# A change to a kernel

A Trainium2 kernel in raw Bass. Each change is traced through the code before it is run; then its result is given, and at the end why.

## The inputs

From the reference program:

~~~python
D_MODEL = 1024
BATCH = 1
SEQ = 512
DEPTH = 1
HGRN_HEADS = 8
HGRN_DK = 128
HGRN_DV = 128
HGRN_WIDTH = HGRN_HEADS * HGRN_DK
HGRN_CHUNK = 64
CONV_CH = D_MODEL // 2
CONV_WIDTH = 31
N_EXPERTS = 16
N_GROUPS = 4
EXPERTS_PER_GROUP = N_EXPERTS // N_GROUPS
TOP_K = 2
EXPERT_FF = 512
IN_COLS = 4 * HGRN_WIDTH + 2 * CONV_CH + 2 * D_MODEL
EPS = 1e-6
kernel_name = "hgrn2_conformer_gated_moe_adaln"
_drawn_inputs = setup_inputs
def setup_inputs(seed: int = 0) -> dict:
    key = jax.random.key(seed)
    ks = jax.random.split(key, 24)
    f32 = jnp.float32
    def nrm(k, shape, scale):
        return jax.random.normal(k, shape, f32) * scale
    H_DV = HGRN_HEADS * HGRN_DV
    return {
        "x": nrm(ks[0], (BATCH, SEQ, D_MODEL), 1.0),
        "c": nrm(ks[1], (BATCH, D_MODEL), 1.0),
        "w_ada": nrm(ks[2], (DEPTH, D_MODEL, 6 * D_MODEL), 0.5 * D_MODEL ** -0.5),
        "b_ada": nrm(ks[3], (DEPTH, 6 * D_MODEL), 0.02),
        "norm_mix_g": 1.0 + nrm(ks[4], (DEPTH, D_MODEL), 0.02),
        "w_in": nrm(ks[5], (DEPTH, D_MODEL, IN_COLS), D_MODEL ** -0.5),
        "hgrn_lb_logits": nrm(ks[6], (DEPTH, HGRN_WIDTH), 0.5),
        "hgrn_onorm_g": 1.0 + nrm(ks[7], (DEPTH, HGRN_HEADS, HGRN_DV), 0.02),
        "w_o_hgrn": nrm(ks[8], (DEPTH, H_DV, D_MODEL), H_DV ** -0.5),
        "conv_w": nrm(ks[9], (DEPTH, CONV_WIDTH, CONV_CH), CONV_WIDTH ** -0.5),
        "conv_b": nrm(ks[10], (DEPTH, CONV_CH), 0.02),
        "conv_ln_g": 1.0 + nrm(ks[11], (DEPTH, CONV_CH), 0.02),
        "conv_ln_b": nrm(ks[12], (DEPTH, CONV_CH), 0.02),
        "w_o_conv": nrm(ks[13], (DEPTH, CONV_CH, D_MODEL), CONV_CH ** -0.5),
        "w_out": nrm(ks[14], (DEPTH, D_MODEL, D_MODEL), D_MODEL ** -0.5),
        "norm_ffn_g": 1.0 + nrm(ks[15], (DEPTH, D_MODEL), 0.02),
        "w_router": nrm(ks[16], (D_MODEL, N_EXPERTS), D_MODEL ** -0.5),
        "router_bias": nrm(ks[17], (N_EXPERTS,), 0.01),
        "w_gate_e": nrm(ks[18], (DEPTH, N_EXPERTS, D_MODEL, EXPERT_FF), D_MODEL ** -0.5),
        "w_up_e": nrm(ks[19], (DEPTH, N_EXPERTS, D_MODEL, EXPERT_FF), D_MODEL ** -0.5),
        "w_down_e": nrm(ks[20], (DEPTH, N_EXPERTS, EXPERT_FF, D_MODEL), EXPERT_FF ** -0.5),
        "final_norm_g": 1.0 + nrm(ks[21], (D_MODEL,), 0.02),
    }
def setup_inputs(seed=0):
    import zlib
    import numpy as np
    out = dict(_drawn_inputs(seed))
    spreads = {}
    factors = {'norm_mix_g': 4.899,
     'hgrn_onorm_g': 22.958,
     'conv_b': 34.136,
     'conv_ln_g': 51.424,
     'conv_ln_b': 64.0,
     'final_norm_g': 7.608,
     'norm_ffn_g': 8.0,
     'router_bias': 8.0}
    for name, (base, spread) in spreads.items():
        noise = np.random.default_rng([zlib.crc32(name.encode()), seed]).standard_normal(out[name].shape)
        drawn = base * np.exp(spread * noise) if base else spread * noise
        out[name] = __import__('jax').numpy.asarray(drawn.astype(out[name].dtype))
    for name, factor in factors.items():
        out[name] = (out[name] * factor).astype(out[name].dtype)
    return out
~~~

## The kernel

This version passes the check below. Parts that the changes do not touch are left out, as marked.

~~~python
from contextlib import ExitStack
import concourse.bass as bass
from concourse import mybir
import numpy as np
F32 = mybir.dt.float32
F32R = mybir.dt.float32r
I32 = mybir.dt.int32
ACT = mybir.ActivationFunctionType
ALU = mybir.AluOpType
AX = mybir.AxisListType
P = 128
T = 512
D = 1024
KT = D // P
TT = T // P
QH = 4
DK = 128
QSCALE = DK ** -0.5
CC = 512
CT = CC // P
CW = 31
PADW = CW - 1
NE = 16
FF = 512
EPS = 1e-6
CHW = 256
NUNIT = QH * TT
NLEV = 7
NJ = 24
NPAIR = 2 * T
PADIDX = 1 << 14
C_C, C_BADA, C_GMIX, C_LB, C_ON = 0, 8, 24, 32, 40
C_CW, C_CB, C_LG, C_LB2, C_WR = 48, 48 + CT * CW, 52 + CT * CW, 56 + CT * CW, 60 + CT * CW
C_ALL = C_WR + KT * NE
K_ID, K_ONE, K_MD, K_MC, K_MV, K_TRI, K_IO = 0, 128, 256, 384, 512, 640, 768
K_W4, K_VAL = K_IO + P, K_IO + P + 4
K_ALL = K_VAL + 2 * TT
ADA_DVE = (4, 1, 2, 3, 7)
# ... lines 39 to 51 left out
def trunk_kernel(nc, xT, x, cols, consts, masks, w_ada, b_ada_row, w_in, w_o_hgrn, w_o_conv,
# ... lines 53 to 65 left out
    with ctx:
# ... lines 67 to 69 left out
        def region(name, nbytes):
            placed[name] = top[0]
            top[0] += (nbytes + 63) // 64 * 64
            assert top[0] <= nc.sbuf_usable_end, (name, top[0])
        def at(name, where, shape, dt=F32, plus=0):
            return nc.alloc_sbuf_tensor_at(name, shape, dt, offset=placed[where] + plus)
# ... lines 76 to 118 left out
        rows = at("rows", "ON0", [P, 4, D])
        x2_t = at("x2_t", "Q", [P, TT, D])
# ... lines 121 to 124 left out
        con_t = at("con_t", "CONST", [P, K_ALL])
# ... lines 126 to 133 left out
        nst = at("nst", "SMALL", [P, 8], F32, 256)
        wsel = at("wsel", "SMALL", [P, 2, TT], F32, 288)
        jobs_i = at("jobs_i", "SMALL", [P, NJ + 8], I32, 320)
        nsq = at("nsq", "SMALL", [P, TT, 4], F32, 448)
        idx_s = at("idx_s", "SMALL", [P, NJ], I32, 512)
        idx_g = at("idx_g", "SMALL", [P, NJ], I32, 608)
# ... lines 140 to 150 left out
        y_sb = at("y_sb", "F", [P, D], F32, 4096)
        he_hi = at("he_hi", "F", [P, KT * P], F32R, 8192)
        he_lo = at("he_lo", "F", [P, KT * P], F32R, 12288)
        sg_t = at("sg_t", "TOT", [P, FF])
        a_t = at("a_t", "TOT", [P, FF], F32, 2048)
        ae_hi = at("ae_hi", "TOT", [P, 4 * P], F32R, 4096)
        ae_lo = at("ae_lo", "TOT", [P, 4 * P], F32R, 6144)
        gfin = at("gfin", "TMP", [P, D])
        fin = [at("fin0", "HT", [P, 2, D]), at("fin1", "HT", [P, 2, D], F32, 8192),
               at("fin2", "HT", [P, 2, D], F32, 16384), at("fin3", "HT", [P, 2, D], F32, 24576)]
        fsq = at("fsq", "ST", [P, D])
        fsq2 = at("fsq2", "ST", [P, D], F32, 4096)
        rt = at("rt", "ST", [P, 32, TT * NE])
        slot1 = at("slot1", "ST", [P, 2 * TT, P])
        job1 = at("job1", "ST", [P, 2 * TT, NJ], F32, 4 * 28 * TT * NE)
        proj = ctx.enter_context(nc.psum_tensor("proj", [P, 2, 512], F32))
        pp = ctx.enter_context(nc.psum_tensor("pp", [P, 1024], F32))
        ha = ctx.enter_context(nc.psum_tensor("ha", [P, 4, 512], F32))
        ident = con_t[:, K_ID:K_ID + P]
        ones = con_t[:, K_ONE:K_ONE + P]
        mean_d = con_t[:, K_MD:K_MD + P]
# ... lines 172 to 174 left out
        sem = lambda name: ctx.enter_context(nc.semaphore(name))
# ... lines 176 to 238 left out
        s_x2d = sem("x2_done")
# ... lines 240 to 256 left out
        s_ig = sem("gather_indices_done")
# ... lines 258 to 276 left out
        s_y = sem("y_evacuated")
        s_yc = sem("scatter_index_copied")
        s_sp = [sem(f"spacer{i}_set") for i in range(2)]
        s_ys = sem("y_scattered")
        s_fl = [sem(f"final_loaded{i}") for i in range(TT)]
        s_gl = sem("final_gain_loaded")
        s_f1 = sem("final_first_added")
        s_f2 = sem("final_second_added")
        s_fr = sem("final_root_inverted")
        s_fo = sem("final_done")
        s_fa = sem("final_act")
        s_out = sem("out_written")
        block = ctx.enter_context(nc.Block())
        def evacuated(eng, s):
            eng.wait_ge(s_free[s % 2], s // 2 + 1)
        def tile_ready(eng, s):
            eng.wait_ge(s_tile, s + 1)
        last_step = {n: s for s, (_, _, n, _) in enumerate(steps)}
        def chunk_used(eng, n):
            eng.wait_ge(s_tile, last_step[n] + 1)
        def tblk(ap, m, half):
            return ap.rearrange("p (b two m) -> p b two m", two=2, m=m)[:, :, half, :]
        def flat(t):
            return t[:, :, :].rearrange("p h t -> p (h t)") if len(t.shape) == 3 else t[:, :]
        SLOT = {}
        def place(step, what):
            SLOT.setdefault(step, []).append(what)
# ... lines 304 to 311 left out
        O_NORM, O_SPLIT = {}, {}
# ... lines 313 to 318 left out
        POOL_SPLITS = [steps[at_step[z]][2] + 1 for z in (("q", 4), ("q", 6), ("gb", 6))]
# ... lines 320 to 328 left out
        ADA_AT = [52, 54, 55] + [q for q in range(at_step[("ga", 0)], at_step[("ya", 7)] + 1) if q % 4 != 3]
# ... lines 330 to 334 left out
        def chunk_source(n):
            kind, i = chunks[n]
            win = w_in[0].rearrange("(k p) n -> p k n", p=P)
            o = {"q": 0, "fz": 1024, "iv": 2048, "og": 3072, "ca": 4096, "cb": 4608,
                 "ga": 5120, "gb": 6144}
            if kind in o:
                return win[:, :, o[kind] + CHW * i:o[kind] + CHW * (i + 1)]
            if kind == "yb":
                return w_o_conv[0].rearrange("(k p) n -> p k n", p=P)[:, :, 512 * i:512 * (i + 1)]
            w = w_o_hgrn if kind == "ya" else w_out
            return w[0].rearrange("(k p) n -> p k n", p=P)[:, :, CHW * i:CHW * (i + 1)]
        def chunk_view(ap, n):
            return ap[:, n % 2, :].rearrange("p (k n) -> p k n", k=4 if chunks[n][0] == "yb" else 8)
        def expert_view(ap, c):
            return ap[:, :].rearrange("p (k n) -> p k n", k=2 if c >= 4 else 4)
        def expert_load(eng, e, c, part=None):
            w, kk = (w_gate, 4) if c < 2 else (w_up, 4) if c < 4 else (w_down, 2)
            src = w[0].rearrange("e (k p) n -> p e k n", p=P)[:, bass.ds(e, 1), kk * (c % 2):kk * (c % 2) + kk, :]
            dst = e_raw[c][:, :].rearrange("p (o k n) -> p o k n", o=1, k=kk)
            if part:
                dst, src = dst[:, :, 0:1, 0:part], src[:, :, 0:1, 0:part]
            eng.dma_start(dst, src).then_inc(s_er[c], 16)
        NCH = len(chunks)
        @block.sync
        def _(sp):
            sp.dma_start(cols_t[:, :], cols).then_inc(s_par, 16)
            sp.dma_start(con_t[:, :], consts).then_inc(s_par, 16)
            sp.dma_start(xt_t[:, :, :], xT.rearrange("(k p) t -> p k t", p=P)).then_inc(s_xt, 16)
            wa = w_ada[0].rearrange("(k p) n -> p k n", p=P)
            for i in (0, 4, 1, 5, 2, 6, 3, 7):
                sp.dma_start(ada_w[i][:, :, :], wa[:, :, CHW * i:CHW * (i + 1)]).then_inc(s_ada[i], 16)
            for n in range(NCH):
# ... lines 367 to 377 left out
                if chunks[n] == ("wo", 0):
                    chunk_used(sp, n - 1)
                    sp.dma_start(x2_t[:, :, :], x.rearrange("(a p) d -> p a d", p=P)).then_inc(s_x, 16)
            sp.wait_ge(s_lo, NCH)
            sp.wait_ge(s_aa, 16 * 8)
            for c in range(3):
                expert_load(sp, 0, c)
            for tt in range(TT):
                sp.wait_ge(s_h2, tt + 1)
                sp.dma_start(h2_dram[P * tt:P * (tt + 1), :], h2_t[:, tt, :]).then_inc(s_h2w, 16)
            expert_load(sp, 0, 3)
            sp.wait_ge(s_n2, 1)
            sp.dma_start(gfin[:, :], g_final.broadcast_to([P, D])).then_inc(s_gl, 16)
            sp.wait_ge(s_lg, 1)
            expert_load(sp, 0, 4)
            sp.wait_ge(s_jb, 1)
            sp.wait_ge(s_ig, 1)
            expert_load(sp, 0, 5)
            sp.wait_ge(s_g, 16)
            e1 = sp.value_load(jobs_i[0:1, 1:2], min_val=0, max_val=NE - 1)
            for c in range(4):
                sp.wait_ge(s_lg2, c + 1)
                expert_load(sp, e1, c)
            before_last = sp.value_load(jobs_i[0:1, NJ:NJ + 1], min_val=14, max_val=21)
            def raw_free(i, c):
                if c < 4:
                    sp.wait_ge(s_lg2, 4 * i + (c - 3))
                else:
                    sp.wait_ge(s_ld2, 2 * i + (c - 7))
# ... lines 407 to 418 left out
                            expert_load(sp, now, c)
            for c in (4, 5):
                sp.wait_ge(s_ld2, 2 * before_last + (c - 3))
                expert_load(sp, NE - 1, c)
            sp.wait_ge(s_ys, 16 * before_last + 48)
            for tt in range(TT):
                sp.dma_start(fin[tt][:, :, :], y_dram.rearrange("(c a p) d -> a p c d", c=2, p=P)[tt]).then_inc(s_fl[tt], 16)
            for tt in range(TT):
                sp.wait_ge(s_fo, tt + 1)
                sp.dma_start(out[P * tt:P * (tt + 1), :], fin[tt][:, 0, :]).then_inc(s_out, 16)
            sp.wait_ge(s_out, 16 * TT)
        @block.tensor
        def _(pe):
            def mm3(outap, a_hi, a_lo, b_hi, b_lo, first, last):
                pe.matmul(outap, a_hi, b_hi, start=first, stop=False)
                pe.matmul(outap, a_hi, b_lo, start=False, stop=False)
                return pe.matmul(outap, a_lo, b_hi, start=False, stop=last)
# ... lines 436 to 519 left out
            def layernorm_part(n):
                if n == 0:
                    pe.wait_ge(s_cv, CW * CT)
                    pe.wait_ge(s_st, 16)
                else:
                    pe.wait_ge(s_la, 1)
                for ct in range(CT):
                    mm = pe.matmul(pp[:, 512 * n:512 * n + 512], mean_c, (usq if n else acc)[:, ct, :],
                                   start=(ct == 0), stop=(ct == CT - 1))
                mm.then_inc(s_l1, 1)
            def rows_part(n):
                pe.wait_ge(s_aa, 16 * 8)
                if n:
                    pe.wait_ge(s_rw, 1)
                else:
                    pe.wait_ge(s_rt, 2)
                for b in range(4):
                    mm = pe.matmul(ha[:, b, :], ones, ada_acc[:, 2 * n + b // 2, 512 * (b % 2):512 * (b % 2) + 512],
                                   start=True, stop=True)
                mm.then_inc(s_ar, 1)
# ... lines 540 to 582 left out
            def h2_transpose(tt):
                pe.wait_ge(s_h2, tt + 1)
                if tt == 0:
                    pe.wait_ge(s_rw, 2)
                if tt >= 2:
                    pe.wait_ge(s_h2c, tt - 1)
                for k in range(KT):
                    mm = pe.transpose(ha[:, 2 * (tt % 2) + k // 4, P * (k % 4):P * (k % 4) + P],
                                      h2_t[:, tt, P * k:P * k + P], ident)
                mm.then_inc(s_h2p, 1)
            def logits(tt):
                pe.wait_ge(s_h2c, tt + 1)
                for k in range(KT):
                    mm = pe.matmul(pp[0:NE, P * tt:P * tt + P], cols_t[:, C_WR + NE * k:C_WR + NE * k + NE],
                                   h2T[:, k, P * tt:P * tt + P], start=(k == 0), stop=(k == KT - 1))
                return mm
# ... lines 599 to 613 left out
            for t2 in range(TT - 1):
                for tt in range(t2 + 1, TT):
                    pe.matmul(pp[:, 576 + NE * tt:576 + NE * tt + NE], ones, chosen[:, NE * t2:NE * t2 + NE],
                              start=False, stop=(t2 == TT - 2))
            pe.matmul(pp[:, 640:704], ones, chosen, start=True, stop=True).then_inc(s_rk, 1)
            for c in range(2 * TT):
                pe.wait_ge(s_oh1, c + 1)
                mm = pe.matmul(pp[:, 704:704 + NJ], slot1[:, c, :], job1[:, c, :], start=(c == 0), stop=(c == 2 * TT - 1))
            mm.then_inc(s_ix, 1)
            gate_ps, up_ps = proj[:, 0, :], proj[:, 1, :]
            def tokens(i, first=False):
                pe.wait_ge(s_g, 16 * (i + 1))
                if first:
                    pe.wait_ge(s_ig, 1)
                else:
                    pe.wait_ge(s_hel, i)
                for k in range(KT):
                    mm = pe.transpose(pp[:, P * k:P * k + P], xg[:, P * k:P * k + P], ident)
                mm.then_inc(s_xp, 1)
            def half(i, c, ps):
                pe.wait_ge(s_lg2, 4 * i + c + 1)
                hi, lo = expert_view(e_hi[c], c), expert_view(e_lo[c], c)
                for k in range(4):
                    kk = 4 * (c % 2) + k
                    mm = mm3(ps, he_hi[:, P * kk:P * kk + P], he_lo[:, P * kk:P * kk + P],
                             hi[:, k, :], lo[:, k, :], kk == 0, kk == KT - 1)
                mm.then_inc(s_eu[c], 1)
            def gate(i, first=False):
                pe.wait_ge(s_hel, i + 1)
                if not first:
                    pe.wait_ge(s_sg, i)
                half(i, 0, gate_ps)
                half(i, 1, gate_ps)
            def up(i, first=False):
                if not first:
                    pe.wait_ge(s_a, i)
                half(i, 2, up_ps)
                half(i, 3, up_ps)
            def act_t(i, first=False):
                pe.wait_ge(s_a, i + 1)
                if not first:
                    pe.wait_ge(s_ael, i)
                for k in range(4):
                    mm = pe.transpose(ha[:, 0, P * k:P * k + P], a_t[:, P * k:P * k + P], ident)
                mm.then_inc(s_ad, 1)
            def down(i):
                pe.wait_ge(s_ael, i + 1)
                pe.wait_ge(s_y, i + 1)
                for c in (4, 5):
                    pe.wait_ge(s_ld2, 2 * i + c - 3)
# ... lines 664 to 688 left out
        def raw_ready(eng, n):
            eng.wait_ge(s_raw[n % 2], 16 * (n // 2 + 1))
        def expert_raw(eng, j, c):
            eng.wait_ge(s_er[c], 16 * (j + 1))
            return e_raw[c]
        @block.scalar
        def _(act):
# ... lines 696 to 698 left out
            for k in range(KT):
                act.activation(xsq[:, k, :], xt_t[:, k, :], ACT.Square).then_inc(s_xsq, 1)
            act.wait_ge(s_eps, 1)
            act.wait_ge(s_p0, 1)
            act.activation(rst[:, :], pp[:, 0:T], ACT.Sqrt, bias=eps_c[:, 0:1]).then_inc(s_sq0, 1)
            def load_table(func, n):
                if n:
                    act.wait_ge(s_wm, n)
                act.activation(warm[:, :], eps_c[:, 0:1], func).then_inc(s_wm, 1)
            def split_hi(n):
                raw_ready(act, n)
                if n >= 2:
                    chunk_used(act, n - 2)
                act.activation(w_hi[:, n % 2, :], w_raw[:, n % 2, :], ACT.Copy).then_inc(s_hi, 1)
# ... lines 713 to 718 left out
            def evacuate(s, kind, tile, n, t):
# ... lines 720 to 758 left out
                elif kind == "wo":
# ... lines 760 to 762 left out
                    for j in range(2):
# ... lines 764 to 766 left out
                        act.activation(fsq[:, CHW * (q % 4):CHW * (q % 4) + CHW] if q % 8 < 4 else
                                       fsq2[:, CHW * (q % 4):CHW * (q % 4) + CHW],
                                       x2_t[:, tt, CHW * (tile // 2):CHW * (tile // 2) + CHW], ACT.Square,
                                       accum_out=nsq[:, tt, tile // 2:tile // 2 + 1]).then_inc(s_xs, 1)
            def o_split(qd, h):
                act.wait_ge(s_oo, QH * qd + h + 1)
                if qd:
                    act.wait_ge(s_x3, 2)
                act.activation(on_hi[qd][:, h, :], o_t[:, h, :], ACT.Copy).then_inc(s_oh, 1)
            def ada_load(g):
                wa = w_ada[0].rearrange("(k p) n -> p k n", p=P)
                if g >= 2:
                    act.wait_ge(s_aa, 8 * (g - 1))
                else:
                    act.wait_ge(s_ol, 2 * QH)
                for pc in range(2):
                    col = 2 * D + CHW * (2 * (g // 2) + pc)
                    kk = slice(4 * (g % 2), 4 * (g % 2) + 4)
                    act.dma_start(ada_p[pc][:, kk, :], wa[:, kk, col:col + CHW]).then_inc(s_ap[g % 2], 16)
            def item(what):
                if what[0] == "x1":
                    act.wait_ge(s_x1, what[1] + 1)
                    act.activation(kd_t[:, :, :].rearrange("p a b -> p (a b)"),
                                   ha[:, 0:3, :].rearrange("p a b -> p (a b)"), ACT.Copy).then_inc(s_kd, 1)
                elif what[0] == "x3":
                    act.wait_ge(s_x3, what[1] + 1)
                    act.activation(o_t[:, :, :], ha[:, :, :], ACT.Copy).then_inc(s_oc, 1)
                    act.activation(osq[:, :, :], ha[:, :, :], ACT.Square).then_inc(s_oc, 1)
                elif what[0] == "x4":
                    act.wait_ge(s_x4, what[1] + 1)
                    act.activation(osq[:, :, :], ha[:, :, :], ACT.Sqrt, bias=eps_c[:, 0:1]).then_inc(s_rt, 1)
                elif what == ("ln", 0):
                    act.wait_ge(s_ld, 1)
                    act.activation(usq[:, :, :], acc[:, :, :], ACT.Square).then_inc(s_la, 1)
                elif what == ("ln", 1):
                    act.wait_ge(s_l1, 2)
                    act.wait_ge(s_rdone, 2)
                    act.activation(rst[:, :], pp[:, 512:1024], ACT.Sqrt, bias=eps_c[:, 0:1]).then_inc(s_la, 1)
                    for ct in range(CT):
                        act.wait_ge(s_ld, 3 + ct)
# ... lines 807 to 814 left out
                elif what[0] == "row":
                    act.wait_ge(s_ar, what[1] + 1)
                    act.activation(rows[:, 2 * what[1]:2 * what[1] + 2, :].rearrange("p a (b n) -> p (a b) n", b=2),
                                   ha[:, :, :], ACT.Copy).then_inc(s_rw, 1)
            for s, (kind, tile, n, t) in enumerate(steps):
                if kind == "wo" and tile == 1:
# ... lines 821 to 831 left out
            act.wait_ge(s_nr, 1)
            act.activation(nst[:, 4:8], nst[:, 0:4], ACT.Sqrt, scale=1.0 / D, bias=eps_c[:, 0:1]).then_inc(s_xs, 1)
            load_table(ACT.Sigmoid, 1)
            def esplit(j, c, first=False):
                src = expert_raw(act, j, c)
                if not first:
                    act.wait_ge(s_eu[c], j)
                act.activation(e_hi[c][:, :], src[:, :], ACT.Copy).then_inc(s_hg if c < 4 else s_hd, 1)
            def h2T_copy(tt):
                act.wait_ge(s_h2p, tt + 1)
                act.activation(h2T[:, :, P * tt:P * tt + P],
                               ha[:, 2 * (tt % 2):2 * (tt % 2) + 2, :].rearrange("p a (k n) -> p (a k) n", n=P),
                               ACT.Copy).then_inc(s_h2c, 1)
# ... lines 845 to 852 left out
            act.wait_ge(s_lg, 1)
            act.activation(sc_T[:, :], pp[0:NE, 0:T], ACT.Sigmoid).then_inc(s_sc, 1)
            load_table(ACT.Silu, 2)
            esplit(0, 3, True)
            def silu(i, first=False):
                act.wait_ge(s_eu[1], i + 1)
                if not first:
                    act.wait_ge(s_a, i)
                act.activation(sg_t[:, :], gate_ps_(), ACT.Silu).then_inc(s_sg, 1)
            def gate_ps_():
                return proj[:, 0, :]
            def tokens_hi(i, first=False):
                act.wait_ge(s_xp, i + 1)
                if not first:
                    act.wait_ge(s_eu[3], i)
                act.activation(he_hi[:, :], pp[:, :], ACT.Copy).then_inc(s_heh, 1)
            def act_hi(i, first=False):
                act.wait_ge(s_ad, i + 1)
                if not first:
                    act.wait_ge(s_eu[5], i)
                act.activation(ae_hi[:, :], ha[:, 0, :], ACT.Copy).then_inc(s_aeh, 1)
            def body(i, second=False):
                esplit(i, 0)
                esplit(i, 1)
                silu(i - 1, second)
                tokens_hi(i)
                esplit(i, 2)
                esplit(i, 3)
                esplit(i - 1, 4, second)
                esplit(i - 1, 5, second)
                act_hi(i - 1, second)
# ... lines 884 to 889 left out
            silu(before_last + 1)
            for c in (4, 5):
                esplit(before_last + 1, c)
            act_hi(before_last + 1)
            load_table(ACT.Sqrt, 3)
            for tt in range(TT):
                act.wait_ge(s_f2, tt + 1)
                if tt:
                    act.wait_ge(s_fa, 2 * tt - 1)
                act.activation(fsq[:, :], fin[tt][:, 1, :], ACT.Square, accum_out=nst[:, tt:tt + 1]).then_inc(s_fa, 1)
                act.wait_ge(s_fa, 2 * tt + 1)
                act.activation(nst[:, 4 + tt:5 + tt], nst[:, tt:tt + 1], ACT.Sqrt, scale=1.0 / D,
                               bias=eps_c[:, 0:1]).then_inc(s_fa, 1)
        @block.vector
        def _(dve):
            dve.memset(eps_c[:, :], EPS).then_inc(s_eps, 1)
# ... lines 906 to 917 left out
            def ada_first(*pieces):
                for k in range(KT):
                    for pc in pieces:
                        if k == 0:
                            dve.wait_ge(s_ada[pc], 16)
                            ins = dve.tensor_scalar(ada_c[:, pc, :], ada_w[pc][:, k, :], cact[:, k:k + 1], None,
                                                    ALU.mult)
                        else:
                            dve.wait_ge(s_ac[pc], k)
                            ins = dve.scalar_tensor_tensor(ada_c[:, pc, :], ada_w[pc][:, k, :], cact[:, k:k + 1],
                                                           ada_c[:, pc, :], ALU.mult, ALU.add)
                        ins.then_inc(s_ac[pc], 1)
            def split_lo(n):
                dve.wait_ge(s_hi, n + 1)
                raw_ready(dve, n)
                if n:
                    dve.wait_ge(s_lo, n)
                dve.tensor_tensor(w_lo[:, n % 2, :], w_raw[:, n % 2, :], w_hi[:, n % 2, :].bitcast(F32),
                                  ALU.subtract).then_inc(s_lo, 1)
            dve.wait_ge(s_ca, 1)
            ada_first(4)
            dve.wait_ge(s_sq0, 1)
            dve.reciprocal(rst[:, :], rst[:, :]).then_inc(s_rdone0, 1)
            def mod_columns(i):
                dve.wait_ge(s_p0, i + 2)
                for n, q in enumerate((2 * i, 8 + 2 * i)):
                    dve.tensor_tensor(mod1[:, q:q + 2], ha[:, i, 2 * n:2 * n + 2], cols_t[:, C_BADA + q:C_BADA + q + 2],
                                      ALU.add).then_inc(s_md, 1)
                dve.wait_ge(s_md, 3 * i + 2)
                dve.scalar_tensor_tensor(mod1[:, 8 + 2 * i:10 + 2 * i], mod1[:, 8 + 2 * i:10 + 2 * i], 1.0,
                                         cols_t[:, C_GMIX + 2 * i:C_GMIX + 2 * i + 2],
                                         ALU.add, ALU.mult).then_inc(s_md, 1)
            def h_low(k):
                dve.wait_ge(s_h32, k + 1)
                dve.wait_ge(s_hh, k + 1)
                dve.tensor_tensor(h_lo[:, k, :], xt_t[:, k, :], h_hi[:, k, :].bitcast(F32),
                                  ALU.subtract).then_inc(s_hl, 1)
# ... lines 955 to 1124 left out
            def o_norm(qd, h):
                dve.wait_ge(s_rt, qd + 1)
                dve.reciprocal(osq[:, h, :], osq[:, h, :]).then_inc(s_or, 1)
                dve.wait_ge(s_or, 2 * QH * qd + 2 * h + 1)
                g = cols_t[:, C_ON + 4 * qd + h:C_ON + 4 * qd + h + 1]
                dve.scalar_tensor_tensor(o_t[:, h, :], o_t[:, h, :], g, osq[:, h, :],
                                         ALU.mult, ALU.mult).then_inc(s_or, 1)
            def o_lo(qd, h):
                dve.wait_ge(s_oh, QH * qd + h + 1)
                dve.tensor_tensor(on_lo[qd][:, h, :], o_t[:, h, :], on_hi[qd][:, h, :].bitcast(F32),
                                  ALU.subtract).then_inc(s_ol, 1)
# ... lines 1136 to 1149 left out
            def merged_lo(tile):
                dve.wait_ge(s_mh, tile + 1)
                sl = tmp[:, tmp_no[at_step[("ga", tile)]] % 2, :]
                dve.tensor_tensor(m_lo[:, tile, :], sl, m_hi[:, tile, :].bitcast(F32), ALU.subtract).then_inc(s_ml, 1)
# ... lines 1154 to 1170 left out
            dve.wait_ge(s_xs, 4 * TT)
            dve.tensor_reduce(nst[:, 0:4], nsq[:, :, :], AX.X, ALU.add).then_inc(s_nr, 1)
            dve.wait_ge(s_xs, 4 * TT + 1)
            dve.reciprocal(nst[:, 4:8], nst[:, 4:8]).then_inc(s_n2, 1)
            dve.wait_ge(s_n2, 2)
            dve.wait_ge(s_xg, 8)
            for tt in range(TT):
                dve.scalar_tensor_tensor(h2_t[:, tt, :], h2_t[:, tt, :], nst[:, 4 + tt:5 + tt], rows[:, 1, :],
                                         ALU.mult, ALU.add).then_inc(s_h2, 1)
            def elo(i, c, first=False):
                src = expert_raw(dve, i, c)
                dve.wait_ge(s_hg, 4 * i + c + 1)
                dve.tensor_tensor(e_lo[c][:, :], src[:, :], e_hi[c][:, :].bitcast(F32),
                                  ALU.subtract).then_inc(s_lg2, 1)
            for c in range(3):
                elo(0, c)
            n_r = [0]
            def go(ins):
                n_r[0] += 1
                ins.then_inc(s_r, 1)
            def settle():
                dve.wait_ge(s_r, n_r[0])
            def r(i, a=0, b=TT * NE):
                return rt[:, i, a:b]
            def four(ap):
                return ap.rearrange("p (g e) -> p g e", e=4)
            def col(ap):
                return ap.rearrange("p (g o) -> p g o", o=1)
            def tt_(o, a, b, op):
                go(dve.tensor_tensor(o, a, b, op))
            def by_tt(ap):
                return ap.rearrange("p (a e) -> p a e", a=TT)
            def largest(o, src):
                go(dve.tensor_reduce(o, src, AX.X, ALU.max))
            w4 = con_t[:, K_W4:K_W4 + 4].rearrange("p (o e) -> p o e", o=1)
            dve.wait_ge(s_ys, 16)
            dve.wait_ge(s_sT, 1)
            scores = pp[:, 512:512 + TT * NE]
# ... lines 1209 to 1289 left out
            settle()
            tt_(rt[:, 15:17, :], twice(job), rt[:, 13:15, :], ALU.mult)
            settle()
            go(dve.tensor_reduce(r(18, 8, 16), rt[:, 15:17, :].rearrange("p c (a e) -> p (c a) e", e=NE), AX.X, ALU.add))
            settle()
            io = con_t[:, K_IO:K_IO + P]
            tt_(job1[:, :, :], io[:, 0:NJ].rearrange("p (o j) -> p o j", o=1).broadcast_to([P, 2 * TT, NJ]),
                col(r(18, 8, 16)).broadcast_to([P, 2 * TT, NJ]), ALU.is_equal)
            settle()
            tt_(job1[:, :, :], job1[:, :, :], col(con_t[:, K_VAL:K_VAL + 2 * TT]).broadcast_to([P, 2 * TT, NJ]), ALU.mult)
            settle()
            for c in range(2 * TT):
                dve.tensor_scalar(slot1[:, c, :], io, r(18, c, c + 1), None, ALU.is_equal).then_inc(s_oh1, 1)
            ge = rt[:, 21:27, :].rearrange("p a b -> p (a b)").rearrange("p (j e) -> p j e", e=NE)
            tt_(ge, io[:, 0:NJ].rearrange("p (j o) -> p j o", o=1).broadcast_to([P, NJ, NE]),
                start_b.broadcast_to([P, NJ, NE]), ALU.is_ge)
            settle()
            go(dve.tensor_reduce(r(19, 16, 16 + NJ), ge, AX.X, ALU.add))
            settle()
            go(dve.tensor_scalar(jobs_i[:, 0:NJ], r(19, 16, 16 + NJ), -1.0, None, ALU.add))
            settle()
            dve.tensor_scalar(jobs_i[:, NJ:NJ + 1], incl[:, NE - 1:NE], -2.0, None, ALU.add).then_inc(s_jb, 1)
            dve.wait_ge(s_ix, 1)
            go(dve.tensor_scalar(r(27, 0, NJ), pp[:, 704:704 + NJ], 0.0, float(PADIDX + 1), ALU.is_equal, ALU.mult))
            settle()
            go(dve.scalar_tensor_tensor(idx_s[:, :], pp[:, 704:704 + NJ], -1.0, r(27, 0, NJ), ALU.add, ALU.add))
            settle()
            dve.tensor_single_scalar(idx_g[:, :], idx_s[:, :], T - 1, ALU.bitwise_and).then_inc(s_ig, 1)
            dve.memset(nst[:, 0:1], 0.0).then_inc(s_y, 1)
            elo(0, 3)
            def tokens_lo(i):
                dve.wait_ge(s_heh, i + 1)
                dve.tensor_tensor(he_lo[:, :], pp[:, :], he_hi[:, :].bitcast(F32), ALU.subtract).then_inc(s_hel, 1)
            def product(i, first=False):
                dve.wait_ge(s_sg, i + 1)
                dve.wait_ge(s_eu[3], i + 1)
                if not first:
                    dve.wait_ge(s_ad, i)
                dve.tensor_tensor(a_t[:, :], proj[:, 1, :], sg_t[:, :], ALU.mult).then_inc(s_a, 1)
            def act_lo(i):
                dve.wait_ge(s_aeh, i + 1)
                dve.tensor_tensor(ae_lo[:, :], ha[:, 0, :], ae_hi[:, :].bitcast(F32), ALU.subtract).then_inc(s_ael, 1)
            def y_out(i):
                dve.wait_ge(s_eu[5], i + 1)
                dve.wait_ge(s_ys, 16 * (i + 1))
                dve.tensor_tensor(y_sb[:, :], ha[:, 1:3, :].rearrange("p a n -> p (a n)"), rows[:, 3, :],
                                  ALU.mult).then_inc(s_y, 1)
            def body(i, second=False):
                elo(i, 0)
                elo(i, 1)
                product(i - 1, second)
                tokens_lo(i)
                elo(i, 2)
                elo(i, 3)
                if not second:
                    y_out(i - 2)
                act_lo(i - 1)
            tokens_lo(0)
            before_last = dve.value_load(jobs_i[0:1, NJ:NJ + 1], min_val=14, max_val=21)
            body(1, True)
            with dve.Fori(2, before_last + 2) as i:
                body(i)
            product(before_last + 1)
            src = expert_raw(dve, before_last + 1, 4)
            dve.wait_ge(s_hd, 2 * before_last + 3)
            dve.wait_ge(s_ld2, 2 * before_last + 2)
            dve.tensor_tensor(e_lo[4][:, :], src[:, :], e_hi[4][:, :].bitcast(F32), ALU.subtract).then_inc(s_ld2, 1)
            y_out(before_last)
            act_lo(before_last + 1)
            y_out(before_last + 1)
            dve.wait_ge(s_gl, 16)
            for tt in range(TT + 1):
                if tt < TT:
                    dve.wait_ge(s_fl[tt], 16)
                    dve.scalar_tensor_tensor(fin[tt][:, 0, :], fin[tt][:, 0, :], wsel[:, 0, tt:tt + 1], x2_t[:, tt, :],
                                             ALU.mult, ALU.add).then_inc(s_f1, 1)
                    dve.wait_ge(s_f1, tt + 1)
                    dve.scalar_tensor_tensor(fin[tt][:, 1, :], fin[tt][:, 1, :], wsel[:, 1, tt:tt + 1], fin[tt][:, 0, :],
                                             ALU.mult, ALU.add).then_inc(s_f2, 1)
                if tt:
                    q = tt - 1
                    dve.wait_ge(s_fa, 2 * q + 2)
                    dve.reciprocal(nst[:, 4 + q:5 + q], nst[:, 4 + q:5 + q]).then_inc(s_fr, 1)
                    dve.wait_ge(s_fr, q + 1)
                    dve.wait_ge(s_f2, q + 1)
                    dve.scalar_tensor_tensor(fin[q][:, 0, :], fin[q][:, 1, :], nst[:, 4 + q:5 + q], gfin[:, :],
                                             ALU.mult, ALU.mult).then_inc(s_fo, 1)
        @block.gpsimd
        def _(pool):
            pool.dma_start(rb_t[:, :], router_bias.broadcast_to([P, NE])).then_inc(s_ys, 16)
            pool.wait_ge(s_rdone0, 1)
            for half_ in range(2):
                xs = xt_t[:, 4 * half_:4 * half_ + 4, :]
# ... lines 1383 to 1390 left out
            def totals(qd):
                pool.wait_ge(s_fd, 4 * qd + 4)
                if qd:
                    pool.wait_ge(s_x2, 1)
                    pool.wait_ge(s_ss, 5)
                for l in range(1, NLEV + 1):
                    src = flat(tot[l - 1]).rearrange("p (b two) -> p b two", two=2)
                    if l > 1:
                        pool.wait_ge(s_tot, NLEV * qd + l - 1)
                    pool.tensor_tensor(flat(tot[l]).rearrange("p (b o) -> p b o", o=1), src[:, :, 0:1], src[:, :, 1:2],
                                       ALU.mult).then_inc(s_tot, 1)
            def split_lo(n):
                pool.wait_ge(s_hi, n + 1)
                raw_ready(pool, n)
                pool.wait_ge(s_lo, n)
                pool.tensor_tensor(w_lo[:, n % 2, :], w_raw[:, n % 2, :], w_hi[:, n % 2, :].bitcast(F32),
                                   ALU.subtract).then_inc(s_lo, 1)
            for s, (kind, tile, n, t) in enumerate(steps):
# ... lines 1409 to 1435 left out
                if (1, QH - 1) in O_NORM.get(s, ()):
                    pool.wait_ge(s_cl, CT)
                    pool.memset(ada_acc[:, :, :], 0.0).then_inc(s_az, 1)
            def gather(i, first=False):
                if not first:
                    pool.wait_ge(s_xp, i)
                    pool.wait_ge(s_g, 16 * i)
                pool.tensor_copy(gi[:, :], idx_g[:, bass.ds(i, 1)]).then_inc(s_gc, 1)
                pool.wait_ge(s_gc, i + 1)
                pool.wait_ge(s_sp[0], i + 1)
                pool.tensor_tensor(spacer[0][:, :], ones[:, 0:1], ones[:, 0:1], ALU.mult).then_inc(s_sp[0], 1)
                pool.indirect_dma_start(xg[:, :], None, h2_dram,
                                        bass.IndirectOffsetOnAxis(ap=gi[:, 0:1], axis=0)).then_inc(s_g, 16)
            def scatter(i):
                pool.wait_ge(s_ys, 16 * (i + 1))
                pool.tensor_copy(si[:, :], idx_s[:, bass.ds(i, 1)]).then_inc(s_yc, 1)
                pool.wait_ge(s_yc, i + 1)
                pool.wait_ge(s_y, i + 2)
                pool.wait_ge(s_sp[1], i + 1)
                pool.tensor_tensor(spacer[1][:, :], ones[:, 0:1], ones[:, 0:1], ALU.mult).then_inc(s_sp[1], 1)
                pool.indirect_dma_start(y_dram, bass.IndirectOffsetOnAxis(ap=si[:, 0:1], axis=0), y_sb[:, :], None,
                                        bounds_check=NPAIR - 1, oob_is_err=False).then_inc(s_ys, 16)
            def down_lo(j, cs=(4, 5)):
                for c in cs:
                    src = expert_raw(pool, j, c)
                    pool.wait_ge(s_hd, 2 * j + c - 3)
                    pool.tensor_tensor(e_lo[c][:, :], src[:, :], e_hi[c][:, :].bitcast(F32),
                                       ALU.subtract).then_inc(s_ld2, 1)
            for sp_ in range(2):
                pool.tensor_tensor(spacer[sp_][:, :], ones[:, 0:1], ones[:, 0:1], ALU.mult).then_inc(s_sp[sp_], 1)
            pool.wait_ge(s_ig, 1)
            pool.wait_ge(s_h2w, 16 * TT)
            pool.wait_ge(s_h2p, TT)
            before_last = pool.value_load(jobs_i[0:1, NJ:NJ + 1], min_val=14, max_val=21)
            gather(0, True)
            gather(1)
            gather(2)
            down_lo(0)
# ... lines 1474 to 1482 left out
def kernel(**inputs):
# ... lines 1484 to 1486 left out
    def per_channel(v):
        return v.reshape(-1, P).T
# ... lines 1489 to 1495 left out
    consts = np.concatenate([np.eye(P, dtype=np.float32), one, one / D, one / CC, one / DK,
                             np.triu(one, 1), np.tile(np.arange(P, dtype=np.float32), (P, 1)),
                             np.tile(np.array([4, 3, 2, 1], np.float32), (P, 1)),
# ... lines 1499 to 1517 left out
    for name, v in feed.items():
        v = np.ascontiguousarray(v)
        arrays[f"in_{name}"] = v
        args.append(nc.dram_tensor(f"in_{name}", v.shape, mybir.dt.from_np(v.dtype), kind="ExternalInput").ap())
    args.append(nc.dram_tensor("h2_rows", (T, D), F32, kind="Internal").ap())
    args.append(nc.dram_tensor("y_rows", (NPAIR, D), F32, kind="Internal").ap())
    args.append(nc.dram_tensor("out_0", (T, D), F32, kind="ExternalOutput").ap())
# ... lines 1525 to 1528 left out
~~~

## The check

Each version is built for the chip and then run in the instruction-level simulator with its race detector on. The run must end, and the outputs must be finite and agree with the reference within bounds. A version can fail by a data race, a semaphore race, a deadlock, NaN or inf, wrong values, a read of memory that it has not written, or a refusal by the build. The simulator fills memory that was never written with NaN and refuses most reads of bytes that still belong to an earlier tile.

## Change 1, to the kernel above

~~~diff
--- before.py
+++ after.py
@@ -28,7 +28,6 @@
 NLEV = 7
 NJ = 24
 NPAIR = 2 * T
-PADIDX = 1 << 14
 C_C, C_BADA, C_GMIX, C_LB, C_ON = 0, 8, 24, 32, 40
 C_CW, C_CB, C_LG, C_LB2, C_WR = 48, 48 + CT * CW, 52 + CT * CW, 56 + CT * CW, 60 + CT * CW
 C_ALL = C_WR + KT * NE
@@ -156,13 +155,14 @@
         ae_hi = at("ae_hi", "TOT", [P, 4 * P], F32R, 4096)
         ae_lo = at("ae_lo", "TOT", [P, 4 * P], F32R, 6144)
         gfin = at("gfin", "TMP", [P, D])
-        fin = [at("fin0", "HT", [P, 2, D]), at("fin1", "HT", [P, 2, D], F32, 8192),
-               at("fin2", "HT", [P, 2, D], F32, 16384), at("fin3", "HT", [P, 2, D], F32, 24576)]
+        fin = [at(f"fin{i}", "HT", [P, D], F32, 8192 * i) for i in range(TT)]
+        fo = [at(f"fo{i}", "HT", [P, D], F32, 8192 * i + 4096) for i in range(TT)]
         fsq = at("fsq", "ST", [P, D])
         fsq2 = at("fsq2", "ST", [P, D], F32, 4096)
+        wslot = at("wslot", "RST", [P, NJ])
         rt = at("rt", "ST", [P, 32, TT * NE])
         slot1 = at("slot1", "ST", [P, 2 * TT, P])
-        job1 = at("job1", "ST", [P, 2 * TT, NJ], F32, 4 * 28 * TT * NE)
+        job1 = at("job1", "CS", [P, 2 * TT, 2, NJ])
         proj = ctx.enter_context(nc.psum_tensor("proj", [P, 2, 512], F32))
         pp = ctx.enter_context(nc.psum_tensor("pp", [P, 1024], F32))
         ha = ctx.enter_context(nc.psum_tensor("ha", [P, 4, 512], F32))
@@ -280,9 +280,9 @@
         s_ys = sem("y_scattered")
         s_fl = [sem(f"final_loaded{i}") for i in range(TT)]
         s_gl = sem("final_gain_loaded")
-        s_f1 = sem("final_first_added")
-        s_f2 = sem("final_second_added")
-        s_fr = sem("final_root_inverted")
+        s_xw = sem("x2_rows_written")
+        s_wj = sem("slot_weights_copied")
+        s_fr = sem("final_root_steps")
         s_fo = sem("final_done")
         s_fa = sem("final_act")
         s_out = sem("out_written")
@@ -386,6 +386,8 @@
                 sp.wait_ge(s_h2, tt + 1)
                 sp.dma_start(h2_dram[P * tt:P * (tt + 1), :], h2_t[:, tt, :]).then_inc(s_h2w, 16)
             expert_load(sp, 0, 3)
+            sp.wait_ge(s_x2d, 8)
+            sp.dma_start(y_dram[0:T, :].rearrange("(a p) d -> p a d", p=P), x2_t[:, :, :]).then_inc(s_xw, 16)
             sp.wait_ge(s_n2, 1)
             sp.dma_start(gfin[:, :], g_final.broadcast_to([P, D])).then_inc(s_gl, 16)
             sp.wait_ge(s_lg, 1)
@@ -422,10 +424,10 @@
                 expert_load(sp, NE - 1, c)
             sp.wait_ge(s_ys, 16 * before_last + 48)
             for tt in range(TT):
-                sp.dma_start(fin[tt][:, :, :], y_dram.rearrange("(c a p) d -> a p c d", c=2, p=P)[tt]).then_inc(s_fl[tt], 16)
+                sp.dma_start(fin[tt][:, :], y_dram[P * tt:P * (tt + 1), :]).then_inc(s_fl[tt], 16)
             for tt in range(TT):
                 sp.wait_ge(s_fo, tt + 1)
-                sp.dma_start(out[P * tt:P * (tt + 1), :], fin[tt][:, 0, :]).then_inc(s_out, 16)
+                sp.dma_start(out[P * tt:P * (tt + 1), :], fo[tt][:, :]).then_inc(s_out, 16)
             sp.wait_ge(s_out, 16 * TT)
         @block.tensor
         def _(pe):
@@ -618,7 +620,8 @@
             pe.matmul(pp[:, 640:704], ones, chosen, start=True, stop=True).then_inc(s_rk, 1)
             for c in range(2 * TT):
                 pe.wait_ge(s_oh1, c + 1)
-                mm = pe.matmul(pp[:, 704:704 + NJ], slot1[:, c, :], job1[:, c, :], start=(c == 0), stop=(c == 2 * TT - 1))
+                mm = pe.matmul(pp[:, 704:704 + 2 * NJ], slot1[:, c, :], job1[:, c, :, :].rearrange("p a j -> p (a j)"),
+                               start=(c == 0), stop=(c == 2 * TT - 1))
             mm.then_inc(s_ix, 1)
             gate_ps, up_ps = proj[:, 0, :], proj[:, 1, :]
             def tokens(i, first=False):
@@ -893,10 +896,10 @@
             act_hi(before_last + 1)
             load_table(ACT.Sqrt, 3)
             for tt in range(TT):
-                act.wait_ge(s_f2, tt + 1)
+                act.wait_ge(s_fl[tt], 16)
                 if tt:
                     act.wait_ge(s_fa, 2 * tt - 1)
-                act.activation(fsq[:, :], fin[tt][:, 1, :], ACT.Square, accum_out=nst[:, tt:tt + 1]).then_inc(s_fa, 1)
+                act.activation(fsq[:, :], fin[tt][:, :], ACT.Square, accum_out=nst[:, tt:tt + 1]).then_inc(s_fa, 1)
                 act.wait_ge(s_fa, 2 * tt + 1)
                 act.activation(nst[:, 4 + tt:5 + tt], nst[:, tt:tt + 1], ACT.Sqrt, scale=1.0 / D,
                                bias=eps_c[:, 0:1]).then_inc(s_fa, 1)
@@ -1293,10 +1296,13 @@
             go(dve.tensor_reduce(r(18, 8, 16), rt[:, 15:17, :].rearrange("p c (a e) -> p (c a) e", e=NE), AX.X, ALU.add))
             settle()
             io = con_t[:, K_IO:K_IO + P]
-            tt_(job1[:, :, :], io[:, 0:NJ].rearrange("p (o j) -> p o j", o=1).broadcast_to([P, 2 * TT, NJ]),
+            tt_(job1[:, :, 0, :], io[:, 0:NJ].rearrange("p (o j) -> p o j", o=1).broadcast_to([P, 2 * TT, NJ]),
                 col(r(18, 8, 16)).broadcast_to([P, 2 * TT, NJ]), ALU.is_equal)
             settle()
-            tt_(job1[:, :, :], job1[:, :, :], col(con_t[:, K_VAL:K_VAL + 2 * TT]).broadcast_to([P, 2 * TT, NJ]), ALU.mult)
+            tt_(job1[:, :, 1, :], job1[:, :, 0, :],
+                col(wsel[:, :, :].rearrange("p a b -> p (a b)")).broadcast_to([P, 2 * TT, NJ]), ALU.mult)
+            settle()
+            tt_(job1[:, :, 0, :], job1[:, :, 0, :], col(con_t[:, K_VAL:K_VAL + 2 * TT]).broadcast_to([P, 2 * TT, NJ]), ALU.mult)
             settle()
             for c in range(2 * TT):
                 dve.tensor_scalar(slot1[:, c, :], io, r(18, c, c + 1), None, ALU.is_equal).then_inc(s_oh1, 1)
@@ -1310,11 +1316,16 @@
             settle()
             dve.tensor_scalar(jobs_i[:, NJ:NJ + 1], incl[:, NE - 1:NE], -2.0, None, ALU.add).then_inc(s_jb, 1)
             dve.wait_ge(s_ix, 1)
-            go(dve.tensor_scalar(r(27, 0, NJ), pp[:, 704:704 + NJ], 0.0, float(PADIDX + 1), ALU.is_equal, ALU.mult))
-            settle()
-            go(dve.scalar_tensor_tensor(idx_s[:, :], pp[:, 704:704 + NJ], -1.0, r(27, 0, NJ), ALU.add, ALU.add))
+            ids = pp[:, 704:704 + NJ]
+            go(dve.tensor_scalar(r(27, 0, NJ), ids, 0.0, con_t[:, K_VAL + TT:K_VAL + TT + 1], ALU.is_equal, ALU.mult))
+            go(dve.tensor_scalar(r(27, NJ, 2 * NJ), ids, 0.0, float(T), ALU.is_equal, ALU.mult))
+            settle()
+            go(dve.scalar_tensor_tensor(idx_s[:, :], ids, -1.0, r(27, 0, NJ), ALU.add, ALU.add))
             settle()
             dve.tensor_single_scalar(idx_g[:, :], idx_s[:, :], T - 1, ALU.bitwise_and).then_inc(s_ig, 1)
+            dve.wait_ge(s_ig, 1)
+            dve.tensor_tensor(idx_s[:, :], idx_g[:, :], r(27, NJ, 2 * NJ), ALU.add).then_inc(s_wj, 1)
+            dve.tensor_copy(wslot[:, :], pp[:, 704 + NJ:704 + 2 * NJ]).then_inc(s_wj, 1)
             dve.memset(nst[:, 0:1], 0.0).then_inc(s_y, 1)
             elo(0, 3)
             def tokens_lo(i):
@@ -1332,8 +1343,8 @@
             def y_out(i):
                 dve.wait_ge(s_eu[5], i + 1)
                 dve.wait_ge(s_ys, 16 * (i + 1))
-                dve.tensor_tensor(y_sb[:, :], ha[:, 1:3, :].rearrange("p a n -> p (a n)"), rows[:, 3, :],
-                                  ALU.mult).then_inc(s_y, 1)
+                dve.scalar_tensor_tensor(y_sb[:, :], ha[:, 1:3, :].rearrange("p a n -> p (a n)"), wslot[:, bass.ds(i, 1)],
+                                         rows[:, 3, :], ALU.mult, ALU.mult).then_inc(s_y, 1)
             def body(i, second=False):
                 elo(i, 0)
                 elo(i, 1)
@@ -1345,6 +1356,7 @@
                     y_out(i - 2)
                 act_lo(i - 1)
             tokens_lo(0)
+            dve.wait_ge(s_wj, 2)
             before_last = dve.value_load(jobs_i[0:1, NJ:NJ + 1], min_val=14, max_val=21)
             body(1, True)
             with dve.Fori(2, before_last + 2) as i:
@@ -1358,22 +1370,13 @@
             act_lo(before_last + 1)
             y_out(before_last + 1)
             dve.wait_ge(s_gl, 16)
-            for tt in range(TT + 1):
-                if tt < TT:
-                    dve.wait_ge(s_fl[tt], 16)
-                    dve.scalar_tensor_tensor(fin[tt][:, 0, :], fin[tt][:, 0, :], wsel[:, 0, tt:tt + 1], x2_t[:, tt, :],
-                                             ALU.mult, ALU.add).then_inc(s_f1, 1)
-                    dve.wait_ge(s_f1, tt + 1)
-                    dve.scalar_tensor_tensor(fin[tt][:, 1, :], fin[tt][:, 1, :], wsel[:, 1, tt:tt + 1], fin[tt][:, 0, :],
-                                             ALU.mult, ALU.add).then_inc(s_f2, 1)
-                if tt:
-                    q = tt - 1
-                    dve.wait_ge(s_fa, 2 * q + 2)
-                    dve.reciprocal(nst[:, 4 + q:5 + q], nst[:, 4 + q:5 + q]).then_inc(s_fr, 1)
-                    dve.wait_ge(s_fr, q + 1)
-                    dve.wait_ge(s_f2, q + 1)
-                    dve.scalar_tensor_tensor(fin[q][:, 0, :], fin[q][:, 1, :], nst[:, 4 + q:5 + q], gfin[:, :],
-                                             ALU.mult, ALU.mult).then_inc(s_fo, 1)
+            for tt in range(TT):
+                inv = nst[:, 4 + tt:5 + tt]
+                dve.wait_ge(s_fa, 2 * tt + 2)
+                dve.reciprocal(inv, inv).then_inc(s_fr, 1)
+                dve.wait_ge(s_fr, tt + 1)
+                dve.wait_ge(s_fl[tt], 16)
+                dve.scalar_tensor_tensor(fo[tt][:, :], fin[tt][:, :], inv, gfin[:, :], ALU.mult, ALU.mult).then_inc(s_fo, 1)
         @block.gpsimd
         def _(pool):
             pool.dma_start(rb_t[:, :], router_bias.broadcast_to([P, NE])).then_inc(s_ys, 16)
@@ -1454,7 +1457,7 @@
                 pool.wait_ge(s_sp[1], i + 1)
                 pool.tensor_tensor(spacer[1][:, :], ones[:, 0:1], ones[:, 0:1], ALU.mult).then_inc(s_sp[1], 1)
                 pool.indirect_dma_start(y_dram, bass.IndirectOffsetOnAxis(ap=si[:, 0:1], axis=0), y_sb[:, :], None,
-                                        bounds_check=NPAIR - 1, oob_is_err=False).then_inc(s_ys, 16)
+                                        compute_op=ALU.add).then_inc(s_ys, 16)
             def down_lo(j, cs=(4, 5)):
                 for c in cs:
                     src = expert_raw(pool, j, c)
@@ -1464,6 +1467,8 @@
             for sp_ in range(2):
                 pool.tensor_tensor(spacer[sp_][:, :], ones[:, 0:1], ones[:, 0:1], ALU.mult).then_inc(s_sp[sp_], 1)
             pool.wait_ge(s_ig, 1)
+            pool.wait_ge(s_wj, 1)
+            pool.wait_ge(s_xw, 16)
             pool.wait_ge(s_h2w, 16 * TT)
             pool.wait_ge(s_h2p, TT)
             before_last = pool.value_load(jobs_i[0:1, NJ:NJ + 1], min_val=14, max_val=21)
~~~

### Trace

1. The hunks in order.
 - `PADIDX` goes.
 - `fin` shrinks to [P, D] per tile in HT (offset 8192*i) and `fo` takes offset 8192*i + 4096. `wslot` [P, 24] is placed in RST. `job1` moves from ST to CS as [P, 8, 2, 24].
 - `s_f1` and `s_f2` go; `s_xw` and `s_wj` come.
 - SP writes `x2_t` to `y_dram[0:T]` and loads one row block per `fin`.
 - PE's index matmul widens to `pp[:, 704:752]`.
 - ACT's final Square waits on `s_fl[tt]`.
 - DVE builds both job1 planes, rewrites the index code, copies `wslot`, scales in `y_out`, waits `s_wj` 2 and shortens the final loop.
 - Pool's scatter becomes `compute_op=ALU.add` without bounds, and Pool waits `s_wj` 1 and `s_xw` 16.

2. Placement. Each `fin` or `fo` takes 4096 bytes, so `fin3` is at 24576 and `fo3` at 28672, ending at 32768. The old `fin3` was 8192 bytes at 24576 and had the same end. `wslot` takes 96 bytes, and `rst` spans 512 floats; its last printed user is the layer-norm stage, well before the router. `job1` takes 8*2*24*4 = 1536 bytes in CS. That region's size and last users are in omitted lines, so nothing is concluded about it.

3. The x2 rows. SP waits `s_x2d` 8 and writes rows 0..511. Pool waits `s_xw` 16 before any gather, hence before any scatter. DRAM rows 0..511 are therefore complete before the first accumulate; the Trainium skill's DMA page asks for the full completion count, which 16 is. The increments of `s_x2d` are in omitted lines.

4. The widened matmul. Columns 704 + 48 = 752 stay inside pp's second bank (512..1023) and do not meet scores at 512:576 or counts at 576:704. Its first matmul has start=True, which clears the bank's bits. The earlier groups there have ended, as `s_rk` marks before it. For c = 0..7 the loop waits `s_oh1` c+1. Both job1 planes are settled before slot1 starts incrementing `s_oh1`, so the moving operand is ready.

5. Job1 order. Plane 0 gets the equality, settle; plane 1 gets plane 0 times `wsel`, settle; plane 0 is then multiplied in place by the value column, settle. Plane 1 thus reads the pure one-hot. The flattening of `wsel` gives c = pair*4 + tt, the same order as the eight value columns. The result at (slot, job) is the weight, and 0 on an empty slot.

6. Index arithmetic. The value columns' definition is partly omitted; the old code subtracts 1 from an id and masks with 511, which fits pair id + 1. If column TT holds T + p + 1, an empty slot gives 0 - 1 + T + p + 1 = T + p. `idx_g` is p, and `idx_s` becomes p + 512. A real pair such as id 701 gives 700, `idx_g` 188, `idx_s` 188. Within a job each real token appears once and pads have distinct rows at 512 and above, so no duplicate index arises inside one DMA. Both r(27) writes (columns 0:24 and 24:48) fit 64 columns and are settled before use.

7. Rewriting `idx_s`. The bitwise op reads `idx_s` and increments `s_ig`; DVE then waits `s_ig` 1 before overwriting `idx_s`. That increments `s_wj` to 1, and Pool waits for 1 before any read of `idx_s`. Closed.

8. The next instruction is `dve.tensor_copy(wslot[:, :], pp[:, 704 + NJ:704 + 2 * NJ]).then_inc(s_wj, 1)`, which brings `s_wj` to 2. It reads PSUM columns 728..751 after `s_ig` has already reached 1. Who overwrites them? `tokens(0)` on PE runs `pe.transpose(pp[:, P * k:P * k + P], ...)` for k = 0..7, and k = 5 writes 640..767, over the same bytes.

9. What holds `tokens(0)`? It waits `s_g` 16 and, as first, `s_ig` 1. `s_ig` precedes the copy. `s_g` 16 comes from Pool's `gather(0, True)`. Before that gather Pool waits `s_ig` 1, `s_wj` 1, `s_xw` 16, `s_h2w` 64, `s_h2p` 4, then `s_gc` 1 and `s_sp[0]` 1. The `s_wj` wait is met by the index add, one instruction before the copy. None of the others follows the copy. `gather(0)` loads `xg` from `h2_dram` and reads nothing of `wslot`.

10. Could some other wait close it? DVE's own `s_wj` 2 wait sits after `tokens_lo(0)` and holds only DVE. `s_y` 1 follows the copy, but printed PE waits for it only in `down`, after the transposes. `s_lg2` 4 from `elo(0, 3)` also follows the copy, but PE takes it in `half`, after `tokens(0)` by the data flow. The rest of PE's call order is partly omitted, yet `tokens(0)` itself names only `s_g` and `s_ig`. In the earlier version the last DVE read of the pp ids was settled before `s_ig`, so `s_ig` covered them all; the new copy lies outside that cover.

11. The gather's duration would usually let the short copy finish first, but duration is not an order. The PSUM page of the Trainium skill also says that TensorE and VectorE on one bank and quadrant must be kept apart by a semaphore. The same bank is touched already by transposes k = 4..7. This is an unordered read against write.

12. The accumulating scatter. Each scatter waits `s_ys` 16*(i+1), so scatter 1 waits 32: router bias load plus scatter 0. Accumulates are serial, as the Trainium skill's DMA page requires. But empty slots add `y * 0` into rows 512..639. The only earlier write covers rows 0..511, so these adds read DRAM nobody has written. Those rows are never loaded into `fin`, so outputs would not carry the result; the read itself could be flagged as NaN or unwritten. It comes at scatter 0 at the earliest, later than the pair in steps 8 and 9.

13. `y_out(i)`. `wslot[:, i]` is read after DVE waits `s_wj` 2, and `tokens_lo(0)` before that does not read it. The operands are PSUM `ha`, a [P, 1] SBUF scalar and SBUF `rows`: one PSUM tensor input, legal.

14. Final loop. ACT waits `s_fl[tt]` 16, squares `fin`, then takes the root at `s_fa` 2*tt+1. DVE waits `s_fa` 2*tt+2, reciprocates, waits `s_fr` tt+1, and writes `fo`. For tt = 3 the values are 8 and 4. The removed `s_f2` waits guarded writes that no longer exist. SP waits `s_fo` tt+1 before storing. No cycle appears.

15. Weighing. The arithmetic, final loop and scatter order hold. The fault met first is the `wslot` copy from pp against PE's first token transposes, ordered by no printed semaphore. The add into unwritten rows 512..639 comes later and depends on how the simulator treats DRAM. The forecast is a data race on PSUM.

Verdict before the run: it fails with a data race (chance of passing: 12 in 100).

### Result

The version failed with a data race.

~~~text
RaceCondition: Single-core race (core 0)
READ(rt_164) without proper synchronization with prior op WRITE(e_raw5_131) that updates expert_raw5_loaded to 16, but this READ only waited on expert_raw5_loaded >= 0. The prior op is SDMA packets on HWDGE queue of SP (qSPDynamicHW) engines 0,1,2,3,4,5,6,7,8,9,10,11,12,13,14,15 (#64 on engine 0).
Prior Instruction I-284 :  SP DMACopy wait:S[gather_indices_done]>=1 out=[dt.float32@e_raw5_131_set:[[2048, 128], [1024, 2], [1, 1024]]] in=[dt.float32@in_w_down_set+262144:[[1024, 128], [131072, 2], [1, 1024]]] queue=qSPDynamicHW mode=Copy oob_is_err=True cce_op=AluOpType.bypass single_packet=False ant_dge_precooked=True  update:S[expert_raw5_loaded]+=16
Current Instruction I-5763 : DVE TensorTensor wait:S[gather_indices_done]>=1 out=[dt.int32@idx_s_118_set:[[24, 128], [1, 24]]] in=[dt.int32@idx_g_119_set:[[24, 128], [1, 24]], dt.float32@rt_164_set+1752:[[2048, 128], [1, 24]]] op=AluOpType.add  update:S[slot_weights_copied]++1
~~~

## Trying a fix

I-284 is SP's `expert_load(sp, 0, 5)`. It waits `s_ig` 1 and writes `e_raw5`, whose bytes `rt` shares. I-5763 is DVE's new index add. Its `rt` offset 1752 is 27*64 + 24, the start of `r(27, NJ, 2 * NJ)`. The change placed this read after the `idx_g` op that raises `s_ig`, so nothing holds the load back. Step 7 checked only `idx_s`. The `wslot` copy has the same slip against `tokens(0)`, as steps 8 to 10 found. `s_ig` must follow the last reads of `rt` and `pp`: settle the mask and the copy, then let the add raise `s_ig`. This covers every waiter, so `s_wj` becomes needless. Step 12's accumulate into unwritten rows 512..639 is a separate fault; one DMA writes them first.

~~~diff
--- before.py
+++ after.py
@@ -282,5 +282,4 @@
         s_gl = sem("final_gain_loaded")
         s_xw = sem("x2_rows_written")
-        s_wj = sem("slot_weights_copied")
         s_fr = sem("final_root_steps")
         s_fo = sem("final_done")
@@ -389,4 +388,5 @@
             sp.wait_ge(s_x2d, 8)
             sp.dma_start(y_dram[0:T, :].rearrange("(a p) d -> p a d", p=P), x2_t[:, :, :]).then_inc(s_xw, 16)
+            sp.dma_start(y_dram[T:T + P, :], x2_t[:, 0, :]).then_inc(s_xw, 16)
             sp.wait_ge(s_n2, 1)
             sp.dma_start(gfin[:, :], g_final.broadcast_to([P, D])).then_inc(s_gl, 16)
@@ -1323,8 +1323,8 @@
             go(dve.scalar_tensor_tensor(idx_s[:, :], ids, -1.0, r(27, 0, NJ), ALU.add, ALU.add))
             settle()
-            dve.tensor_single_scalar(idx_g[:, :], idx_s[:, :], T - 1, ALU.bitwise_and).then_inc(s_ig, 1)
-            dve.wait_ge(s_ig, 1)
-            dve.tensor_tensor(idx_s[:, :], idx_g[:, :], r(27, NJ, 2 * NJ), ALU.add).then_inc(s_wj, 1)
-            dve.tensor_copy(wslot[:, :], pp[:, 704 + NJ:704 + 2 * NJ]).then_inc(s_wj, 1)
+            go(dve.tensor_single_scalar(idx_g[:, :], idx_s[:, :], T - 1, ALU.bitwise_and))
+            go(dve.tensor_copy(wslot[:, :], pp[:, 704 + NJ:704 + 2 * NJ]))
+            settle()
+            dve.tensor_tensor(idx_s[:, :], idx_g[:, :], r(27, NJ, 2 * NJ), ALU.add).then_inc(s_ig, 1)
             dve.memset(nst[:, 0:1], 0.0).then_inc(s_y, 1)
             elo(0, 3)
@@ -1357,5 +1357,4 @@
                 act_lo(i - 1)
             tokens_lo(0)
-            dve.wait_ge(s_wj, 2)
             before_last = dve.value_load(jobs_i[0:1, NJ:NJ + 1], min_val=14, max_val=21)
             body(1, True)
@@ -1468,6 +1467,5 @@
                 pool.tensor_tensor(spacer[sp_][:, :], ones[:, 0:1], ones[:, 0:1], ALU.mult).then_inc(s_sp[sp_], 1)
             pool.wait_ge(s_ig, 1)
-            pool.wait_ge(s_wj, 1)
-            pool.wait_ge(s_xw, 16)
+            pool.wait_ge(s_xw, 32)
             pool.wait_ge(s_h2w, 16 * TT)
             pool.wait_ge(s_h2p, TT)
~~~

`s_ig` now rises when the add completes, after the settled mask and copy, so `e_raw5` and the token transposes follow every read of `rt` and `pp`. The two x2 writes total 32, which Pool awaits before any gather or scatter, and the pad rows start finite. No new cycle appears, since the settle waits only for DVE work. The open risks are the placement of `wslot` in RST and `job1` in CS, and the accumulating indirect DMA, which had not run yet. Chance of passing: 70 in 100.

The patched version passed the check.

The run confirms that the patch cures the fault, but not on a chip, where it was not run. Every `s_ig` waiter now follows both the copy and the add. "is a separate fault" is unproven; step 12 says only that the read "could be flagged". "follow every read of `rt` and `pp`" is false for `pp`: `tokens_lo` reads it after the transposes.

## Why change 1 failed

A semaphore value that is already raised puts no order between a later read on one engine and the work that it releases on another. The message shows this: the load and the add each waited only for `gather_indices_done` at 1, which the instruction before the add had raised. So the read had no wait that covered the load, nor the load any wait that covered the read. In the kernel before the change, each read of `rt` and of the index columns of `pp` between `dve.wait_ge(s_ix, 1)` and the `idx_g` instruction was settled before that instruction, and none came between it and `elo(0, 3)`, so `s_ig` followed them all.

The missing order is real on a chip: the Trainium skill's overview calls unsynchronised access to one memory a hazard.

The trace in hindsight. The outcome was reached by another pair than that of steps 8 to 10, which found the `wslot` copy against PE's transposes. The checker stopped one instruction earlier, so it never judged that pair. By the printed waits it is likely a second race, though part of PE's code is left out, and the patched version orders it too.

Step 7 ends "Closed" for the add after testing only `idx_s`; its operand `r(27, NJ, 2 * NJ)` was exposed to SP's load.

Step 15's "The fault met first is the `wslot` copy" is false: the checker stopped at the add.

The failing run stopped before any scatter, so it did not reach step 12's add into rows 512..639, and the patched version writes those rows first. Step 2 left CS open on omitted lines.

To carry over. When a change adds reads or writes after an instruction whose semaphore releases other engines, list every engine that it releases, directly or through another engine. Check each operand of the new instructions, scratch included, against what those engines then access. A conflicting pair needs an order from some wait, on this semaphore or on another.
